# A change to a kernel

A Trainium2 kernel in Tile for eight cores. Each change is traced through the code before it is run; then its result is given, and at the end why.

## The inputs

From the reference program:

~~~python
D_MODEL = 1024
BATCH = 1
SEQ = 256
DEPTH = 2
GRID_W = 64
CTX_LEN = 256
EPS = 1e-6
N_HEADS = 8
Q_LORA = 384
KV_LORA = 256
QK_NOPE = 64
QK_ROPE = 32
V_HEAD = 64
ROPE_BASE = 10000.0
Q_BLOCK = 128
ATTN_SCALE = (QK_NOPE + QK_ROPE) ** -0.5
HY_WIDTH = 512
HY_EMB = 17
HY_FILTER_HIDDEN = 64
HY_DECAY_MIN = -math.log(1e-2) / 1.5
HY_DECAY_MAX = -math.log(1e-2) / 0.3
D_FF = 2816
N_EXPERTS = 8
TOP_K = 2
N_DENSE = (DEPTH + 1) // 2
N_MOE = DEPTH // 2
KV_START = Q_LORA
HY_START = KV_START + KV_LORA + QK_ROPE
GATE_START = HY_START + 3 * HY_WIDTH
IN_COLS = GATE_START + 2 * D_MODEL
kernel_name = 'hybrid_mla_hyena_moe_dit_trunk'
~~~

The reference program's inputs, by name, type and shape, before any split over the cores:

~~~text
x: bfloat16 [1, 256, 1024]
c: bfloat16 [1, 1024]
ctx: bfloat16 [1, 256, 1024]
c_ctx: bfloat16 [1024]
w_mod: bfloat16 [2, 1024, 6144]
b_mod: bfloat16 [2, 6144]
norm1_g: bfloat16 [2, 1024]
norm2_g: bfloat16 [2, 1024]
w_in: bfloat16 [2, 1024, 4256]
q_norm_g: bfloat16 [2, 384]
kv_norm_g: bfloat16 [2, 256]
w_uq: bfloat16 [2, 384, 768]
w_uk: bfloat16 [2, 256, 512]
w_uv: bfloat16 [2, 256, 512]
hy_short_w: bfloat16 [2, 3, 1536]
hy_short_b: bfloat16 [2, 1536]
hy_w1: bfloat16 [2, 17, 64]
hy_b1: bfloat16 [2, 64]
hy_w2: bfloat16 [2, 64, 64]
hy_b2: bfloat16 [2, 64]
hy_w3: bfloat16 [2, 64, 1024]
hy_freq: bfloat16 [2, 64]
hy_decay: bfloat16 [2, 2, 512]
hy_bias: bfloat16 [2, 512]
w_br_attn: bfloat16 [2, 512, 1024]
w_br_hy: bfloat16 [2, 512, 1024]
w_out: bfloat16 [2, 1024, 1024]
ffn_w_gate: bfloat16 [1, 1024, 2816]
ffn_w_up: bfloat16 [1, 1024, 2816]
ffn_w_down: bfloat16 [1, 2816, 1024]
moe_router: bfloat16 [1, 1024, 8]
moe_w_gate: bfloat16 [1, 8, 1024, 2816]
moe_w_up: bfloat16 [1, 8, 1024, 2816]
moe_w_down: bfloat16 [1, 8, 2816, 1024]
final_g: bfloat16 [1024]
~~~

## The kernel

This version passes the check below. Parts that the changes do not touch are left out, as marked.

~~~python
import math
import numpy as np
import concourse.bass as bass
from concourse import mybir
BF = mybir.dt.bfloat16
F16 = mybir.dt.float16
F32 = mybir.dt.float32
U32 = mybir.dt.uint32
ACT = mybir.ActivationFunctionType
ALU = mybir.AluOpType
AX = mybir.AxisListType
CORES = ("core_a", "core_b", "hbm")
GROUPS = [list(range(8))]
EPS = 1e-6
D = 1024
def input_shard_spec():
    return {
        "x": (None, CORES, None),
        "ctx": (None, CORES, None),
        "w_uq": (None, None, CORES),
        "w_uk": (None, None, CORES),
        "w_uv": (None, None, CORES),
# ... lines 23 to 31 left out
def _tables():
# ... lines 33 to 56 left out
    col = np.tile(np.arange(64, dtype=f32), 4)
# ... lines 58 to 66 left out
    krow = np.zeros((8, 64, 64), f32)
# ... lines 68 to 100 left out
    t["iota"] = np.tile(np.arange(256, dtype=f32)[None, :], (128, 1))
    t["eye8"] = np.eye(8, dtype=f32)
    return t
def kernel(tc, ins, outs):
    nc = tc.nc
    T = {k: nc.inline_tensor(v, name="tab_" + k) for k, v in _tables().items()}
    spid = nc.sync.partition_id()
    V, S, G, PE = nc.vector, nc.scalar, nc.gpsimd, nc.tensor
    ds = bass.ds
    import contextlib
    stack = contextlib.ExitStack()
    with stack:
        P = stack.enter_context(tc.sbuf_pool(name="p1", bufs=1))
        P2 = stack.enter_context(tc.sbuf_pool(name="p2", bufs=2))
        PS = stack.enter_context(tc.psum_pool(name="psmm", bufs=6))
        PT = stack.enter_context(tc.psum_pool(name="pstr", bufs=2))
        def sb(name, shape, dt=F32, tag=None, pool=P):
            return pool.tile(shape, dt, name=name, tag=tag or name)
        def mm_ps(name, shape=(128, 512)):
            return PS.tile(list(shape), F32, name=name, tag="mm")
        def tr_ps(name, shape, dt=F16):
            return PT.tile(list(shape), dt, name=name, tag="tr")
        adma = nc.scalar.dma_start
        hold = [None]
        def after(ins):
            hold[0] = ins.ins
        def dma(out, in_):
            d = nc.sync.dma_start(out=out, in_=in_)
            if hold[0] is not None:
                tc.add_manual_dep(d.ins, hold[0].name,
                                  mybir.DependencyInfo(mybir.DependencyClass.Sync, mybir.DependencyReason.DATA),
                                  reason="bulk load behind the exchange")
            return d
        rows = sb("rows", [64, 128], BF)
        rowb = sb("rowb", [32, 128], BF)
        adma(out=rows[0:8, :], in_=ins["c"].rearrange("o (k p) -> (o k) p", p=128))
        adma(out=rows[8:16, :], in_=ins["c_ctx"].rearrange("(k p) -> k p", p=128))
        dma(out=rows[16:28, :],
            in_=ins["b_mod"].rearrange("l (j n) -> (l j) n", j=6)[:, ds(spid * 128, 128)])
        id16 = sb("id16", [128, 128], F16)
        adma(out=id16[:], in_=T["ident"][:, :])
        adma(out=rows[28:44, :], in_=ins["norm1_g"].rearrange("l (k p) -> (l k) p", p=128))
        x2 = sb("x2", [128, 512])
        x2b = sb("x2b", [128, 512], BF, tag="tB")
        for s, nm in ((0, "x"), (1, "ctx")):
            for h in range(2):
                adma(out=x2b[h * 64 + s * 32:h * 64 + s * 32 + 32, :],
                     in_=ins[nm][0][:, h * 512:(h + 1) * 512])
        k32 = sb("k32", [128, 392], F32)
        adma(out=k32[:], in_=T["pk32"][:, :])
        adma(out=rowb[0:16, :], in_=ins["norm2_g"].rearrange("l (k p) -> (l k) p", p=128))
        adma(out=rowb[16:22, :], in_=ins["q_norm_g"].rearrange("l (k p) -> (l k) p", p=128))
        adma(out=rowb[22:26, :], in_=ins["kv_norm_g"].rearrange("l (k p) -> (l k) p", p=128))
        ident = id16[:]
        wmods, wlats, whgs, wuqs, wuks, wuvs, wbrs, wouts = {}, {}, {}, {}, {}, {}, {}, {}
        def load_wmod(l, js):
            if l not in wmods:
                wmods[l] = sb("wmod%d" % l, [128, 6, 8, 128], BF, tag="wmod")
            wv = ins["w_mod"][l].rearrange("(k p) n -> p k n", p=128)
            for j in js:
                dma(out=wmods[l][:, j, :, :], in_=wv[:, :, ds(spid * 128 + j * 1024, 128)])
        def load_win(l):
            wv = ins["w_in"][l].rearrange("(k p) n -> p k n", p=128)
            wl = sb("wlat%d" % l, [128, 8, 672], BF, tag="wlat")
            wlats[l] = wl
            return [lambda kk=kk: dma(out=wl[:, kk:kk + 2, :], in_=wv[:, kk:kk + 2, 0:672]) for kk in range(0, 8, 2)]
        def load_whg(l):
            wv = ins["w_in"][l].rearrange("(k p) n -> p k n", p=128)
            wh = sb("whg%d" % l, [128, 8, 448], BF, tag="whg")
            for g in range(3):
                dma(out=wh[:, :, g * 64:(g + 1) * 64],
                    in_=wv[:, :, ds(spid * 64 + 672 + g * 512, 64)])
            for g in range(2):
                dma(out=wh[:, :, 192 + g * 128:192 + (g + 1) * 128],
                    in_=wv[:, :, ds(spid * 128 + 2208 + g * 1024, 128)])
            whgs[l] = wh
        def load_attn(l):
            a = sb("wuqr%d" % l, [128, 3, 96], BF, tag="wuqr")
            dma(out=a[:], in_=ins["w_uq"][l].rearrange("(k p) n -> p k n", p=128))
            b = sb("wukvr%d" % l, [128, 2, 2, 64], BF, tag="wukvr")
            dma(out=b[:, 0], in_=ins["w_uk"][l].rearrange("(k p) n -> p k n", p=128))
            dma(out=b[:, 1], in_=ins["w_uv"][l].rearrange("(k p) n -> p k n", p=128))
            wuqs[l], wuks[l] = a, b
        def load_out(l):
            wb = sb("wbr%d" % l, [128, 8, 128], BF, tag="wbr")
            dma(out=wb[0:64], in_=ins["w_br_attn"][l].rearrange("(r p) n -> p r n", p=64))
            dma(out=wb[64:128], in_=ins["w_br_hy"][l].rearrange("(r p) n -> p r n", p=64))
            wbrs[l] = wb
            wo = sb("wout%d" % l, [128, 8, 1024], BF, tag="wout")
            wv = ins["w_out"][l].rearrange("(k p) n -> p k n", p=128)
            wouts[l] = wo
            return [lambda kk=kk: dma(out=wo[:, kk:kk + 1, :], in_=wv[:, kk:kk + 1, :]) for kk in range(8)]
        load_wmod(0, (1, 0))
        wl0 = load_win(0)
        wl0[0]()
        wl0[1]()
        hp = sb("hp", [64, 8], BF)
        hw1 = sb("hw1", [17, 2, 64], BF)
        hw2 = sb("hw2", [64, 2, 64], BF)
        hw3 = sb("hw3", [64, 2, 2, 64], BF)
        hdec = sb("hdec", [128, 2, 2, 64], BF)
        hbias = sb("hbias", [128, 2, 64], BF)
        hsw = sb("hsw", [8, 3, 64], BF)
        adma(out=hw1[:], in_=ins["hy_w1"].rearrange("l k n -> k l n"))
        adma(out=hw2[:], in_=ins["hy_w2"].rearrange("l k n -> k l n"))
        for i, nm in enumerate(("hy_b1", "hy_b2", "hy_freq")):
            G.dma_start(out=hp[:, 2 * i:2 * i + 2], in_=ins[nm].rearrange("l k -> k l"),
                        allow_slow_non_contiguous=True)
        zf = sb("zf", [17, 256], F32)
        adma(out=zf[:], in_=T["zfeat"][:, :])
        for l in range(2):
            dma(out=hw3[:, l], in_=ins["hy_w3"][l].rearrange("k (f c) -> k f c", f=2)[:, :, ds(spid * 64, 64)])
            dma(out=hdec[:, l], in_=ins["hy_decay"][l][:, ds(spid * 64, 64)].partition_broadcast(128))
            dma(out=hbias[:, l], in_=ins["hy_bias"][l][ds(spid * 64, 64)].partition_broadcast(128))
        dma(out=hsw[0:6], in_=ins["hy_short_w"].rearrange("l j (g c) -> (l j) g c", g=3)[:, :, ds(spid * 64, 64)])
        dma(out=hsw[6:8], in_=ins["hy_short_b"].rearrange("l (g c) -> l g c", g=3)[:, :, ds(spid * 64, 64)])
        krow = sb("krow", [128, 64], F32)
        dma(out=krow[64:128, :], in_=T["krow"][:, :, :].rearrange("c a b -> (c a) b")[ds(spid * 64, 64), :])
        k16 = sb("k16", [128, 672], F16)
        dftm = sb("dftm", [128, 2, 512], F16)
        idftm = sb("idftm", [128, 4, 256], F16)
        ropeq = sb("ropeq", [128, 256], F32)
        bgrow = sb("bgrow", [1, 2, 2, 128], BF)
# ... lines 224 to 229 left out
        rtr = sb("rtr", [128, 8, 8], BF)
        fing = sb("fing", [128, 256], BF)
        def load_hyena_consts():
            dma(out=dftm[:], in_=T["dft"][:, :, :])
            dma(out=idftm[:], in_=T["idft"][:, :, :])
        def load_ffn():
            for kk in range(0, 8, 4):
                dma(out=fg[:, kk:kk + 4, 0:352], in_=fgv[:, kk:kk + 4, :])
                dma(out=fg[:, kk:kk + 4, 352:704], in_=fuv[:, kk:kk + 4, :])
        def load_ffn_down():
            for i in range(2):
                dma(out=fd[:, i, :], in_=ins["ffn_w_down"][0][i * 128:(i + 1) * 128, :])
            dma(out=fd[0:96, 2, :], in_=ins["ffn_w_down"][0][256:352, :])
        def load_moe_small():
            dma(out=iota[:], in_=T["iota"][:, :])
            dma(out=selc[:], in_=T["eye8"][:, :].rearrange("a b -> (a b)")[ds(spid * 8, 8)].partition_broadcast(128))
            dma(out=rtr[:], in_=ins["moe_router"][0].rearrange("(k p) e -> p k e", p=128))
            for q in range(4):
                dma(out=fing[q * 32:(q + 1) * 32, :], in_=ins["final_g"][q * 256:(q + 1) * 256].partition_broadcast(32))
        moe_q = []
        def moe_load(n):
            for _ in range(n):
                if moe_q:
                    moe_q.pop(0)()
        prm = sb("prm", [128, 44], F32)
        prb = sb("prb", [128, 26], F32)
        pst = tr_ps("prm_ps", [128, 72], BF)
        ident_b = sb("ident_b", [128, 128], BF)
        V.tensor_copy(ident_b[:], ident)
        PE.transpose(pst[:, 0:44], rows[0:44, :], ident_b[0:44, 0:44])
        V.tensor_copy(prm[:], pst[:, 0:44])
        silc = sb("silc", [128, 8, 2], F16)
        S.activation(silc[:].rearrange("p k s -> p s k"),
                     pst[:, 0:16].rearrange("p (s k) -> p s k", s=2), ACT.Silu)
        psb = tr_ps("prb_ps", [128, 72], BF)
        PE.transpose(psb[:, 0:26], rowb[0:26, :], ident_b[0:26, 0:26])
        V.tensor_copy(prb[:], psb[:, 0:26])
        def n1g(l):
            return prm[:, 28 + l * 8:36 + l * 8]
        def n2g(l):
            return prb[:, l * 8:(l + 1) * 8]
        cw_vx = sb("cw_vx", [128, 8], F32)
        cw_x0 = sb("cw_x0", [64, 8], F32)
        def conv_params():
            pst = tr_ps("cw_ps", [128, 16], BF)
            PE.transpose(pst[:, 0:8], hsw[:].rearrange("a g c -> a (g c)")[:, 0:128], ident_b[0:8, 0:8])
            PE.transpose(pst[0:64, 8:16], hsw[:].rearrange("a g c -> a (g c)")[:, 128:192], ident_b[0:8, 0:8])
            V.tensor_copy(cw_vx[:], pst[:, 0:8])
            V.tensor_copy(cw_x0[:], pst[0:64, 8:16])
        modt, grow = {}, {}
        def send(cc, sem, out, in_, pattern, sizes=None, kind="repeat"):
            return cc.remote_dma_broadcast_einops(out, in_, remote_sem=sem, sizes=sizes, **{kind: pattern})
        def mod_cols(l, parts):
            js = [j for p_ in parts for j in ((0, 1), (3, 4))[p_]]
            ps = mm_ps("ad_ps", (128, 8))
            n = len(js)
            mine = sb("admine%d%d" % (l, parts[0]), [128, n, 2], F32)
            for i, j in enumerate(js):
                for k in range(8):
                    PE.matmul(ps[:, 2 * i:2 * i + 2], lhsT=wmods[l][:, j, k, :], rhs=silc[:, k, :],
                              start=(k == 0), stop=(k == 7))
            for i, j in enumerate(js):
                last = V.tensor_scalar(mine[:, i, :], ps[:, 2 * i:2 * i + 2],
                                       prm[:, 16 + l * 6 + j:17 + l * 6 + j],
                                       1.0 if i % 2 == 1 else 0.0, ALU.add, ALU.add)
            ev = sb("adall%d%d" % (l, parts[0]), [128, 8, 2 * n], F32)
            return mine[:].rearrange("p a b -> p (a b)"), ev, last
        def mod_use(l, parts, ev):
            evv = ev[:].rearrange("p k (a i s) -> p k a i s", a=len(parts), i=2)
            for a, part in enumerate(parts):
                A = sb("moda%d%d" % (l, part), [128, 8, 2], F32)
                g = n1g(l) if part == 0 else n2g(l)
                V.tensor_tensor(A[:], evv[:, :, a, 1, :], g.unsqueeze(2).to_broadcast([128, 8, 2]), ALU.mult)
                modt[l, part] = (A, evv[:, :, a])
        def mod_rows(l):
            ps = mm_ps("gr_ps", (2, 256))
            ones2 = k16[0:1, 448:450]
            for i, j in enumerate((2, 5)):
                for k in range(8):
                    PE.matmul(ps[:, i * 128:(i + 1) * 128], lhsT=silc[:, k, :], rhs=wmods[l][:, j, k, :],
                              start=(k == 0), stop=False)
                PE.matmul(ps[:, i * 128:(i + 1) * 128], lhsT=ones2, rhs=bgrow[0:1, l, i, :],
                          start=False, stop=True)
            mine = sb("grmine%d" % l, [2, 256], F16)
            V.tensor_copy(mine[:], ps[:])
            return mine, sb("grall", [2, 8, 256], F16, tag="mr4")
# ... lines 316 to 336 left out
        def allgather(out, in_, pattern, sizes=None):
            with tc.collective(replica_groups=GROUPS, shared_outs=[out], sems=1) as cc:
                (recv,) = cc.sems
                inc = cc.remote_dma_broadcast_einops(out, in_, remote_sem=recv, repeat=pattern, sizes=sizes)
                cc.wait_inc(recv, inc, acquire=[out])
        def alltoall(out, in_, pattern, sizes=None):
            with tc.collective(replica_groups=GROUPS, shared_outs=[out], sems=1) as cc:
                (recv,) = cc.sems
                inc = cc.remote_dma_broadcast_einops(out, in_, remote_sem=recv, rearrange=pattern, sizes=sizes)
                cc.wait_inc(recv, inc, acquire=[out])
        filt = {}
        hpf = sb("hpf", [64, 6], F32)
        V.tensor_copy(hpf[:], hp[:, 0:6])
        hw1f = sb("hw1f", [17, 2, 64], F32)
        V.tensor_copy(hw1f[:], hw1[:])
        hw2f = sb("hw2f", [64, 2, 64], F32)
        V.tensor_copy(hw2f[:], hw2[:])
        def sin_of(fb, src_ps, b, fr, nm):
            MAG = 12582912.0
            a = fb[0:64, 0:256]
            V.tensor_scalar(a, src_ps, b, fr, ALU.add, ALU.mult)
            n_ = fb[0:64, 256:512]
            V.tensor_scalar(n_, a, 1.0 / (2 * math.pi), MAG, ALU.mult, ALU.add)
            V.tensor_scalar(n_, n_, MAG, 2 * math.pi, ALU.subtract, ALU.mult)
            V.tensor_tensor(a, a, n_, ALU.subtract)
            V.tensor_scalar(a, a, math.pi, -math.pi, ALU.min, ALU.max)
            o = fb[0:64, 512 + 256 * nm:768 + 256 * nm]
            S.activation(o, a, ACT.Sin)
            return o
        def hyena_filter(l):
            fb = sb("fb%d" % l, [128, 2048], F32, tag="agB")
            ps = mm_ps("f1", (64, 256))
            PE.matmul(ps[:], lhsT=hw1f[:, l, :], rhs=zf[:], start=True, stop=True)
            h1 = sin_of(fb, ps[:], hpf[:, l:l + 1], hpf[:, 4 + l:5 + l], 0)
            ps = mm_ps("f2", (64, 256))
            PE.matmul(ps[:], lhsT=hw2f[:, l, :], rhs=h1, start=True, stop=True)
            h2 = sin_of(fb, ps[:], hpf[:, 2 + l:3 + l], hpf[:, 4 + l:5 + l], 1)
            w3 = fb[0:64, 1024:1152]
            V.tensor_copy(w3, hw3[:, l].rearrange("p a b -> p (a b)"))
            dabs = fb[:, 1152:1280]
            S.activation(dabs, hdec[:, l].rearrange("p a b -> p (a b)"), ACT.Abs)
            kk = fb[:, 1280:1536].rearrange("p (a b) -> p a b", a=2)
            for i in range(2):
                S.activation(kk[:, i, :], dabs, ACT.Exp, scale=k32[:, 387 + i:388 + i])
            ps = mm_ps("f3", (128, 256))
            for i in range(2):
                PE.matmul(ps[:, i * 128:(i + 1) * 128], lhsT=h2[:, i * 128:(i + 1) * 128], rhs=w3,
                          start=True, stop=True)
            V.tensor_tensor(fb[:, 1280:1536], fb[:, 1280:1536], ps[:], ALU.mult)
            V.memset(kk[0:1, 0, 64:128], 0.0)
            ka = fb[:, 1536:1792]
            S.activation(ka, fb[:, 1280:1536], ACT.Abs)
            ps = mm_ps("f4", (128, 128))
            for i in range(2):
                PE.matmul(ps[:], lhsT=k32[:, 256:384], rhs=ka[:, i * 128:(i + 1) * 128],
                          start=(i == 0), stop=(i == 1))
            rn = fb[:, 1792:1856]
            rn1 = fb[:, 1856:1984]
            V.tensor_copy(rn1, ps[:])
            V.tensor_tensor(rn, rn1[:, 0:64], rn1[:, 64:128], ALU.add)
            V.reciprocal(rn, rn)
            V.tensor_tensor(kk.rearrange("p i (f c) -> p (i f) c", f=2),
                            kk.rearrange("p i (f c) -> p (i f) c", f=2),
                            rn.unsqueeze(1).to_broadcast([128, 4, 64]), ALU.mult)
            sd = sb("sd", [128, 2, 2, 64], F16, tag="sd")
            kv = kk.rearrange("p i (f c) -> p i f c", f=2)
            V.tensor_tensor(sd[:, 0], kv[:, :, 0, :], kv[:, :, 1, :], ALU.add)
            V.tensor_tensor(sd[:, 1], kv[:, :, 0, :], kv[:, :, 1, :], ALU.subtract)
            ps = mm_ps("f5", (128, 320))
            for ft in range(4):
                for i in range(2):
                    PE.matmul(ps[:, ft * 64:(ft + 1) * 64], lhsT=dftm[:, i, ft * 128:(ft + 1) * 128],
                              rhs=sd[:, 0 if ft < 2 else 1, i, :], start=(i == 0), stop=(i == 1))
            for i in range(2):
                PE.matmul(ps[0:1, 256:320], lhsT=dftm[:, i, 256:257], rhs=sd[:, 0, i, :],
                          start=(i == 0), stop=(i == 1))
            p1 = sb("fp1_%d" % l, [128, 2, 64], F32)
            p2 = sb("fp2_%d" % l, [128, 2, 64], F32)
            p4 = sb("fp4_%d" % l, [128, 2, 64], F32)
            V.tensor_tensor(p1[:], ps[:, 0:128].rearrange("p (a c) -> p a c", a=2),
                            hbias[:, l].unsqueeze(1).to_broadcast([128, 2, 64]), ALU.add)
            V.tensor_copy(p2[:], ps[:, 128:256].rearrange("p (a c) -> p a c", a=2))
            V.memset(p2[0:1, 0, :], 0.0)
            V.tensor_copy(p4[:], p1[:])
            V.tensor_tensor(p4[0:1, 0, :], ps[0:1, 256:320], hbias[0:1, l], ALU.add)
            filt[l] = (p1, p2, p4)
        I32 = mybir.dt.int32
        def rsqrt4(src, eps, nm):
            w = sb("rq" + nm, [128, 8], F32, tag="rq", pool=P2)
            x, x4, y, t, z, t2, z2 = (w[:, i:i + 1] for i in range(7))
            V.tensor_scalar(x, src, eps, None, ALU.add)
            V.tensor_scalar(x4, src, eps, 0.25, ALU.add, ALU.mult)
            V.tensor_scalar(y.bitcast(I32), x.bitcast(I32), -0.5, float(0x5F3759DF), ALU.mult, ALU.add)
            V.scalar_tensor_tensor(t, y, x, y, ALU.mult, ALU.mult)
            V.scalar_tensor_tensor(z, t, -3.0, y, ALU.add, ALU.mult)
            V.scalar_tensor_tensor(t2, z, x4, z, ALU.mult, ALU.mult)
            V.scalar_tensor_tensor(z2, t2, -3.0, z, ALU.add, ALU.mult)
            return z2
        def row_rstd(xt, width, pair, nm):
            junk = sb("junk", [128, 512], BF, tag="tA")
            ss = sb("ss" + nm, [128, 1], F32)
            S.activation(junk[:, 0:width], xt, ACT.Square, accum_out=ss[:])
            ps = mm_ps("ss_ps", (128, 1))
            PE.matmul(ps[:], lhsT=pair, rhs=ss[:], start=True, stop=True)
            return rsqrt4(ps[:], D * EPS, nm)
        def norm_T(l, part, streams, nm):
            r = row_rstd(x2[:], 512, k32[:, 0:128], nm)
            xn = sb("xn", [128, 512], F16, tag="xn")
# ... lines 445 to 459 left out
        attw = {}
        def attn_weights(l):
            wq = sb("wqx%d" % l, [128, 3, 128], F16, tag="wqx")
            for j in range(3):
                g = prb[:, 16 + l * 3 + j:17 + l * 3 + j]
                V.tensor_scalar(wq[:, j, 0:96], wuqs[l][:, j, :], g, None, ALU.mult)
            V.tensor_copy(wq[:, :, 96:112], wq[:, :, 80:96])
            V.tensor_copy(wq[:, :, 112:128], wq[:, :, 64:80])
            wkv = sb("wkv%d" % l, [128, 2, 2, 64], F16, tag="wkv")
            for j in range(2):
                g = prb[:, 22 + l * 2 + j:23 + l * 2 + j]
                V.tensor_scalar(wkv[:, :, j, :], wuks[l][:, :, j, :], g, None, ALU.mult)
            attw[l] = (wq, wkv)
        def mixer(l, w):
            nq = 2 if l == 0 else 1
            TW = 64 if l == 0 else 32
            NT = 8 * TW
            W = nq * 256
            hT = sb("hT%d" % l, [128, 8, 8, TW], F16, tag="agA")
            LT = sb("LT%d" % l, [128, 8, 384], F16, tag="agL")
# ... lines 480 to 524 left out
            def proj(c0, m):
                ps = mm_ps("proj")
                for k in range(8):
                    PE.matmul(ps[0:m, 0:W], lhsT=wh[:, k, c0:c0 + m], rhs=hTv[:, k],
                              start=(k == 0), stop=(k == 7))
                return ps
# ... lines 531 to 543 left out
            OC = sb("OC%d" % l, [128, 8, W], F16, tag="agB")
# ... lines 545 to 553 left out
            for ft in range(4):
                for hf in range(2):
                    PE.matmul(fp[:, ft, 0:nq, :], lhsT=dftm[:, hf, ft * 128:(ft + 1) * 128],
                              rhs=zz[:, hf, 0:nq, :], start=(hf == 0), stop=(hf == 1))
            p1, p2, p4 = filt[l]
            YY = sb("YY", [128, 4, 2, 64], F16, tag="YY")
            ta = sb("ya", [128, 2, 2, 64], F32, tag="ya")
            tb = sb("yb", [128, 2, 2, 64], F32, tag="yb")
            tc_ = sb("yc", [128, 2, 2, 64], F32, tag="tA")
            def bc(p_):
                return p_[:].unsqueeze(2).to_broadcast([128, 2, nq, 64])
            fr, fi = fp[:, 0:2, 0:nq], fp[:, 2:4, 0:nq]
            V.tensor_tensor(ta[:, :, 0:nq], fr, bc(p1), ALU.mult)
            V.tensor_tensor(tb[:, :, 0:nq], fi, bc(p2), ALU.mult)
            V.tensor_tensor(tc_[:, :, 0:nq], fr, bc(p2), ALU.mult)
            G.tensor_tensor(YY[:, 0:2, 0:nq], ta[:, :, 0:nq], tb[:, :, 0:nq], ALU.subtract)
            td = sb("yd", [128, 2, 2, 64], F32, tag="sg")
            V.tensor_tensor(td[:, :, 0:nq], fi, bc(p4), ALU.mult)
            V.tensor_tensor(YY[:, 2:4, 0:nq], tc_[:, :, 0:nq], td[:, :, 0:nq], ALU.add)
            yp = mm_ps("yp", (64, 2, 256))
# ... lines 574 to 688 left out
        wgu = {}
        wdt = {}
        nxt = [0, 0]
        def queue_group(t_):
            g = nxt[0]
            nxt[0] += 1
            wgu[g] = t_
            for a, wv in ((0, wgv), (1, wuv_)):
                for kk in (0, 4):
                    moe_q.append(lambda a=a, wv=wv, kk=kk: dma(
                        out=t_[:, a, kk:kk + 4], in_=wv[:, kk:kk + 4, g * 256:(g + 1) * 256]))
        def queue_down(t_, n):
            for i in range(n):
                f = nxt[1]
                if f >= 22:
                    return
                nxt[1] += 1
                wdt[f] = t_[:, i * 1024:(i + 1) * 1024]
                moe_q.append(lambda f=f: dma(out=wdt[f], in_=wdv[:, f, :]))
        def gview(ap):
            return ap.rearrange("p (a k n) -> p a k n", a=2, k=8)
        mine, ev, last = mod_cols(0, (0,))
        V.tensor_copy(x2[:], x2b[:])
        allgather(ev[:], mine, "R p f -> S p R f")
        mod_use(0, (0,), ev)
        after(last)
        wl0[2]()
        wl0[3]()
        load_whg(0)
        conv_params()
        def l0_hT(i_):
            after(i_)
            load_attn(0)
            load_hyena_consts()
            dma(out=k16[:], in_=T["pk16"][:, :])
            dma(out=ropeq[:], in_=T["ropeq"][:, :])
        def l0_LT(i_):
            after(i_)
            load_wmod(0, (2, 3, 4, 5))
            for l in range(2):
                dma(out=bgrow[:, l], in_=ins["b_mod"][l:l + 1].rearrange("o (j n) -> o j n", j=6)[:, 2:6:3, ds(spid * 128, 128)])
            wo0.extend(load_out(0))
            hyena_filter(0)
            attn_weights(0)
        wo0 = []
        def l0_hy(i_):
            after(i_)
            for f in wo0[0:4]:
                f()
        def l0_att(i_):
            after(i_)
            for f in wo0[4:8]:
                f()
        def l0_mR(i_):
            after(i_)
            load_ffn()
            load_ffn_down()
        def l0_mod():
            a = mod_cols(0, (1,))
            b = mod_rows(0)
            return a, b
        def l0_moduse(m):
            mod_use(0, (1,), m[0][1])
            rows_use(0, m[1][1])
# ... lines 753 to 761 left out
        load_wmod(1, (1, 0, 2, 3, 4, 5))
        for f in load_win(1):
            f()
        load_whg(1)
        load_attn(1)
        wo1 = load_out(1)
        load_moe_small()
        for g in range(4):
            queue_group(gview(sb("wgu%d" % g, [128, 4096], BF)[:]))
        moe_load(6)
        act = sb("fact", [128, 3, 4, 8, 16], BF, tag="th")
        for ft in range(3):
            m = 128 if ft < 2 else 96
            pg = mm_ps("pg")
            pu = mm_ps("pu")
            for kh in range(2):
                for o_, ps in ((0, pg), (352, pu)):
                    for k in range(kh * 4, kh * 4 + 4):
                        PE.matmul(ps[0:m], lhsT=fg[:, k, o_ + ft * 128:o_ + ft * 128 + m], rhs=h2T[:, :, k, :],
                                  start=(k == 0), stop=(k == 7))
            sg = sb("sg", [128, 512], F32, tag="sg")
            S.activation(sg[0:m], pg[0:m], ACT.Silu)
            V.tensor_tensor(act[0:m, ft].rearrange("p i r t -> p r i t"),
                            sg[0:m].rearrange("p (r i t) -> p r i t", r=8, i=4),
                            pu[0:m].rearrange("p (r i t) -> p r i t", r=8, i=4), ALU.mult)
        y0 = sb("y0", [128, 4, 2, 512], BF, tag="y0")
        YR = sb("YR", [128, 4, 2, 512], BF, tag="agC")
        fo = mm_ps("fo")
        cc_ = tc.collective(replica_groups=GROUPS, shared_outs=[YR[:]], sems=2)
# ... lines 791 to 807 left out
        for f in wo1:
            f()
        moe_load(2)
        mine, ev, last = mod_cols(1, (0, 1))
        grm, gre = mod_rows(1)
        with tc.collective(replica_groups=GROUPS, shared_outs=[ev[:], gre[:]], sems=1) as cc:
            inc = send(cc, cc.sems[0], ev[:], mine, "R p f -> S p R f")
            inc += send(cc, cc.sems[0], gre[:], grm[:], "R p f -> S p R f")
            cc.wait_inc(cc.sems[0], inc, acquire=[ev[:], gre[:]])
        hyena_filter(1)
        attn_weights(1)
        for h in range(2):
            for i in range(4):
                PE.matmul(fo[h * 64:(h + 1) * 64, :], lhsT=k16[:, i * 64:64 + i * 64], rhs=YR[:, i, h, :],
                          start=(i == 0), stop=(i == 3), tile_position=(0, h * 64))
        tmp = sb("rtmp", [128, 512], F32, tag="tA")
        V.tensor_tensor(tmp[:], fo[:], grow[0][1][:], ALU.mult)
        V.tensor_tensor(x2[:], x2[:], tmp[:], ALU.add)
        mod_use(1, (0, 1), ev)
        rows_use(1, gre)
# ... lines 828 to 833 left out
        queue_down(sb("wd_ffnd", [128, 3072], BF, tag="ffnd")[:], 3)
        def l1_hT(i_):
            after(i_)
            moe_load(4)
        def l1_LT(i_):
            after(i_)
            moe_load(8)
            t_ = sb("wd_wlat", [128, 5120], BF, tag="wlat")
            queue_group(gview(t_[:, 0:4096]))
            queue_down(t_[:, 4096:5120], 1)
        def l1_hy(i_):
            after(i_)
            moe_load(8)
            for q in range(4):
                h = q // 2
                V.tensor_copy(x1[q * 32:(q + 1) * 32, :], x2[h * 64:h * 64 + 32, (q % 2) * 256:(q % 2 + 1) * 256])
        def l1_att(i_):
            after(i_)
            queue_down(sb("wd_whg", [128, 3072], BF, tag="whg")[:], 3)
            queue_group(gview(sb("wgu7", [128, 4096], BF, tag="agA")[:]))
            queue_group(gview(sb("wgu9", [128, 4096], BF, tag="y0")[:]))
            moe_load(6)
        def l1_mR(i_):
            after(i_)
            moe_load(6)
# ... lines 859 to 864 left out
        XA = sb("XA", [128, 2, 1024], F16, tag="mr4")
        CM = sb("CM", [128, 2, 8], F32)
# ... lines 867 to 933 left out
        yo = [sb("yo0", [128, 2, 512], BF, tag="idftm"), sb("yo1", [128, 2, 512], BF, tag="x2")]
        def moe_hidden(s0, n, nm):
            oh = sb("oh", [128, 2, 96], F16, tag="oh")
            ohw = sb("ohw", [128, 2, 96], F16, tag="ohw")
# ... lines 938 to 966 left out
            return ohT, ma
        def moe_down(ohT, ma, n, h, add):
            ys = sb("ys", [128, 1024], F16, tag="dftm")
            hsl = slice(h * 512, (h + 1) * 512)
            ps = mm_ps("md")
            for f in range(22):
                PE.matmul(ps[0:n], lhsT=ma[:, f, 0:n], rhs=wdt[f][:, hsl], start=(f == 0), stop=(f == 21))
            S.activation(ys[0:n, hsl], ps[0:n], ACT.Copy)
            for i in range(2):
                ps = mm_ps("mo")
                PE.matmul(ps[:], lhsT=ohT[0:n, i, :], rhs=ys[0:n, hsl], start=True, stop=True)
                V.tensor_tensor(yo[h][:, i, :], yo[h][:, i, :], ps[:], ALU.add)
# ... lines 979 to 991 left out
        MR = sb("MR", [128, 2, 1024], BF, tag="mr4")
# ... lines 993 to 1008 left out
        OA = sb("OA", [128, 2, 1024], BF, tag="mr4")
# ... lines 1010 to 1020 left out
~~~

## The check

Each version is built for the chip and then run in the instruction-level simulator with its race detector on. The run must end, and the outputs must be finite and agree with the reference within bounds. A version can fail by a data race, a semaphore race, a deadlock, NaN or inf, wrong values, a read of memory that it has not written, or a refusal by the build. The simulator fills memory that was never written with NaN and refuses most reads of bytes that still belong to an earlier tile. Tile gives a tile its slot at its first write; tiles of one tag take their slots in the order in which the code first writes them, while other ready work may be reordered; a deadlock over slots is found when the kernel is built.

## Change 1, to the kernel above

~~~diff
--- before.py
+++ after.py
@@ -124,34 +124,51 @@
         hold = [None]
         def after(ins):
             hold[0] = ins.ins
-        def dma(out, in_):
+        flight = []
+        def dma(out, in_, depth=4):
             d = nc.sync.dma_start(out=out, in_=in_)
+            sync = mybir.DependencyInfo(mybir.DependencyClass.Sync, mybir.DependencyReason.DATA)
             if hold[0] is not None:
-                tc.add_manual_dep(d.ins, hold[0].name,
-                                  mybir.DependencyInfo(mybir.DependencyClass.Sync, mybir.DependencyReason.DATA),
-                                  reason="bulk load behind the exchange")
+                tc.add_manual_dep(d.ins, hold[0].name, sync, reason="bulk load behind the exchange")
+            if len(flight) >= depth:
+                tc.add_manual_dep(d.ins, flight[-depth].name, sync, reason="few loads in flight")
+            flight.append(d.ins)
             return d
+        warm = sb("warm", [1, 8], F32)
+        V.memset(warm[:], 0.0)
+        S.activation(warm[:, 0:1], warm[:, 1:2], ACT.Silu)
+        def table(func, ins):
+            with tc.issue_after(ins.ins):
+                S.activation(warm[:, 2:3], warm[:, 1:2], func)
+        gdma = nc.gpsimd.dma_start
         rows = sb("rows", [64, 128], BF)
         rowb = sb("rowb", [32, 128], BF)
         adma(out=rows[0:8, :], in_=ins["c"].rearrange("o (k p) -> (o k) p", p=128))
         adma(out=rows[8:16, :], in_=ins["c_ctx"].rearrange("(k p) -> k p", p=128))
-        dma(out=rows[16:28, :],
-            in_=ins["b_mod"].rearrange("l (j n) -> (l j) n", j=6)[:, ds(spid * 128, 128)])
+        nc.sync.dma_start(out=rows[16:28, :],
+                          in_=ins["b_mod"].rearrange("l (j n) -> (l j) n", j=6)[:, ds(spid * 128, 128)])
         id16 = sb("id16", [128, 128], F16)
         adma(out=id16[:], in_=T["ident"][:, :])
-        adma(out=rows[28:44, :], in_=ins["norm1_g"].rearrange("l (k p) -> (l k) p", p=128))
+        gdma(out=rows[28:44, :], in_=ins["norm1_g"].rearrange("l (k p) -> (l k) p", p=128))
+        for i, nm in enumerate(("hy_b1", "hy_b2", "hy_freq")):
+            gdma(out=rows[44 + i:45 + i, :], in_=ins[nm].rearrange("(o l) k -> o (l k)", o=1))
+        hw1 = sb("hw1", [17, 2, 64], BF)
+        adma(out=hw1[:], in_=ins["hy_w1"].rearrange("l k n -> k l n"))
+        zf = sb("zf", [17, 256], F32)
+        adma(out=zf[:], in_=T["zfeat"][:, :])
+        hw2 = sb("hw2", [128, 64], BF)
+        adma(out=hw2[:], in_=ins["hy_w2"].rearrange("l k n -> (l k) n"))
         x2 = sb("x2", [128, 512])
         x2b = sb("x2b", [128, 512], BF, tag="tB")
         for s, nm in ((0, "x"), (1, "ctx")):
             for h in range(2):
-                adma(out=x2b[h * 64 + s * 32:h * 64 + s * 32 + 32, :],
+                gdma(out=x2b[h * 64 + s * 32:h * 64 + s * 32 + 32, :],
                      in_=ins[nm][0][:, h * 512:(h + 1) * 512])
+        gdma(out=rowb[0:16, :], in_=ins["norm2_g"].rearrange("l (k p) -> (l k) p", p=128))
+        gdma(out=rowb[16:22, :], in_=ins["q_norm_g"].rearrange("l (k p) -> (l k) p", p=128))
+        gdma(out=rowb[22:26, :], in_=ins["kv_norm_g"].rearrange("l (k p) -> (l k) p", p=128))
+        ident = id16[:]
         k32 = sb("k32", [128, 392], F32)
-        adma(out=k32[:], in_=T["pk32"][:, :])
-        adma(out=rowb[0:16, :], in_=ins["norm2_g"].rearrange("l (k p) -> (l k) p", p=128))
-        adma(out=rowb[16:22, :], in_=ins["q_norm_g"].rearrange("l (k p) -> (l k) p", p=128))
-        adma(out=rowb[22:26, :], in_=ins["kv_norm_g"].rearrange("l (k p) -> (l k) p", p=128))
-        ident = id16[:]
         wmods, wlats, whgs, wuqs, wuks, wuvs, wbrs, wouts = {}, {}, {}, {}, {}, {}, {}, {}
         def load_wmod(l, js):
             if l not in wmods:
@@ -167,13 +184,11 @@
         def load_whg(l):
             wv = ins["w_in"][l].rearrange("(k p) n -> p k n", p=128)
             wh = sb("whg%d" % l, [128, 8, 448], BF, tag="whg")
-            for g in range(3):
-                dma(out=wh[:, :, g * 64:(g + 1) * 64],
-                    in_=wv[:, :, ds(spid * 64 + 672 + g * 512, 64)])
-            for g in range(2):
-                dma(out=wh[:, :, 192 + g * 128:192 + (g + 1) * 128],
-                    in_=wv[:, :, ds(spid * 128 + 2208 + g * 1024, 128)])
             whgs[l] = wh
+            return ([lambda g=g: dma(out=wh[:, :, g * 64:(g + 1) * 64],
+                                     in_=wv[:, :, ds(spid * 64 + 672 + g * 512, 64)]) for g in range(3)]
+                    + [lambda g=g: dma(out=wh[:, :, 192 + g * 128:192 + (g + 1) * 128],
+                                       in_=wv[:, :, ds(spid * 128 + 2208 + g * 1024, 128)]) for g in (1, 0)])
         def load_attn(l):
             a = sb("wuqr%d" % l, [128, 3, 96], BF, tag="wuqr")
             dma(out=a[:], in_=ins["w_uq"][l].rearrange("(k p) n -> p k n", p=128))
@@ -191,33 +206,27 @@
             wouts[l] = wo
             return [lambda kk=kk: dma(out=wo[:, kk:kk + 1, :], in_=wv[:, kk:kk + 1, :]) for kk in range(8)]
         load_wmod(0, (1, 0))
+        dma(out=k32[:], in_=T["pk32"][:, :])
+        hw3 = sb("hw3", [128, 2, 64], BF)
+        hdec = sb("hdec", [128, 2, 2, 64], BF)
+        hbias = sb("hbias", [128, 2, 64], BF)
+        hsw = sb("hsw", [8, 3, 64], BF)
+        for l in range(2):
+            dma(out=hw3[l * 64:(l + 1) * 64], in_=ins["hy_w3"][l].rearrange("k (f c) -> k f c", f=2)[:, :, ds(spid * 64, 64)])
+            dma(out=hdec[:, l], in_=ins["hy_decay"][l][:, ds(spid * 64, 64)].partition_broadcast(128))
+        dftm = sb("dftm", [128, 2, 512], F16)
         wl0 = load_win(0)
         wl0[0]()
         wl0[1]()
-        hp = sb("hp", [64, 8], BF)
-        hw1 = sb("hw1", [17, 2, 64], BF)
-        hw2 = sb("hw2", [64, 2, 64], BF)
-        hw3 = sb("hw3", [64, 2, 2, 64], BF)
-        hdec = sb("hdec", [128, 2, 2, 64], BF)
-        hbias = sb("hbias", [128, 2, 64], BF)
-        hsw = sb("hsw", [8, 3, 64], BF)
-        adma(out=hw1[:], in_=ins["hy_w1"].rearrange("l k n -> k l n"))
-        adma(out=hw2[:], in_=ins["hy_w2"].rearrange("l k n -> k l n"))
-        for i, nm in enumerate(("hy_b1", "hy_b2", "hy_freq")):
-            G.dma_start(out=hp[:, 2 * i:2 * i + 2], in_=ins[nm].rearrange("l k -> k l"),
-                        allow_slow_non_contiguous=True)
-        zf = sb("zf", [17, 256], F32)
-        adma(out=zf[:], in_=T["zfeat"][:, :])
-        for l in range(2):
-            dma(out=hw3[:, l], in_=ins["hy_w3"][l].rearrange("k (f c) -> k f c", f=2)[:, :, ds(spid * 64, 64)])
-            dma(out=hdec[:, l], in_=ins["hy_decay"][l][:, ds(spid * 64, 64)].partition_broadcast(128))
-            dma(out=hbias[:, l], in_=ins["hy_bias"][l][ds(spid * 64, 64)].partition_broadcast(128))
-        dma(out=hsw[0:6], in_=ins["hy_short_w"].rearrange("l j (g c) -> (l j) g c", g=3)[:, :, ds(spid * 64, 64)])
-        dma(out=hsw[6:8], in_=ins["hy_short_b"].rearrange("l (g c) -> l g c", g=3)[:, :, ds(spid * 64, 64)])
         krow = sb("krow", [128, 64], F32)
-        dma(out=krow[64:128, :], in_=T["krow"][:, :, :].rearrange("c a b -> (c a) b")[ds(spid * 64, 64), :])
+        def load_mixer_small():
+            dma(out=krow[64:128, :], in_=T["krow"][:, :, :].rearrange("c a b -> (c a) b")[ds(spid * 64, 64), :])
+            for l in range(2):
+                dma(out=hbias[:, l], in_=ins["hy_bias"][l][ds(spid * 64, 64)].partition_broadcast(128))
+            dma(out=hsw[0:6], in_=ins["hy_short_w"].rearrange("l j (g c) -> (l j) g c", g=3)[:, :, ds(spid * 64, 64)])
+            dma(out=hsw[6:8], in_=ins["hy_short_b"].rearrange("l (g c) -> l g c", g=3)[:, :, ds(spid * 64, 64)])
+            dma(out=dftm[:], in_=T["dft"][:, :, :])
         k16 = sb("k16", [128, 672], F16)
-        dftm = sb("dftm", [128, 2, 512], F16)
         idftm = sb("idftm", [128, 4, 256], F16)
         ropeq = sb("ropeq", [128, 256], F32)
         bgrow = sb("bgrow", [1, 2, 2, 128], BF)
@@ -230,7 +239,6 @@
         rtr = sb("rtr", [128, 8, 8], BF)
         fing = sb("fing", [128, 256], BF)
         def load_hyena_consts():
-            dma(out=dftm[:], in_=T["dft"][:, :, :])
             dma(out=idftm[:], in_=T["idft"][:, :, :])
         def load_ffn():
             for kk in range(0, 8, 4):
@@ -251,19 +259,20 @@
             for _ in range(n):
                 if moe_q:
                     moe_q.pop(0)()
-        prm = sb("prm", [128, 44], F32)
+        prm = sb("prm", [128, 47], F32)
         prb = sb("prb", [128, 26], F32)
         pst = tr_ps("prm_ps", [128, 72], BF)
         ident_b = sb("ident_b", [128, 128], BF)
         V.tensor_copy(ident_b[:], ident)
-        PE.transpose(pst[:, 0:44], rows[0:44, :], ident_b[0:44, 0:44])
-        V.tensor_copy(prm[:], pst[:, 0:44])
+        PE.transpose(pst[:, 0:47], rows[0:47, :], ident_b[0:47, 0:47])
+        V.tensor_copy(prm[:], pst[:, 0:47])
         silc = sb("silc", [128, 8, 2], F16)
         S.activation(silc[:].rearrange("p k s -> p s k"),
                      pst[:, 0:16].rearrange("p (s k) -> p s k", s=2), ACT.Silu)
-        psb = tr_ps("prb_ps", [128, 72], BF)
-        PE.transpose(psb[:, 0:26], rowb[0:26, :], ident_b[0:26, 0:26])
-        V.tensor_copy(prb[:], psb[:, 0:26])
+        def late_params():
+            psb = tr_ps("prb_ps", [128, 72], BF)
+            PE.transpose(psb[:, 0:26], rowb[0:26, :], ident_b[0:26, 0:26])
+            V.tensor_copy(prb[:], psb[:, 0:26])
         def n1g(l):
             return prm[:, 28 + l * 8:36 + l * 8]
         def n2g(l):
@@ -345,81 +354,82 @@
                 inc = cc.remote_dma_broadcast_einops(out, in_, remote_sem=recv, rearrange=pattern, sizes=sizes)
                 cc.wait_inc(recv, inc, acquire=[out])
         filt = {}
-        hpf = sb("hpf", [64, 6], F32)
-        V.tensor_copy(hpf[:], hp[:, 0:6])
-        hw1f = sb("hw1f", [17, 2, 64], F32)
-        V.tensor_copy(hw1f[:], hw1[:])
-        hw2f = sb("hw2f", [64, 2, 64], F32)
-        V.tensor_copy(hw2f[:], hw2[:])
+        hw1f = sb("hw1f", [17, 128], F32)
+        hw2f = sb("hw2f", [128, 128], F32)
+        G.memset(hw2f[:], 0.0)
         def sin_of(fb, src_ps, b, fr, nm):
             MAG = 12582912.0
-            a = fb[0:64, 0:256]
+            a = fb[:, 0:256]
             V.tensor_scalar(a, src_ps, b, fr, ALU.add, ALU.mult)
-            n_ = fb[0:64, 256:512]
+            n_ = fb[:, 256:512]
             V.tensor_scalar(n_, a, 1.0 / (2 * math.pi), MAG, ALU.mult, ALU.add)
             V.tensor_scalar(n_, n_, MAG, 2 * math.pi, ALU.subtract, ALU.mult)
             V.tensor_tensor(a, a, n_, ALU.subtract)
             V.tensor_scalar(a, a, math.pi, -math.pi, ALU.min, ALU.max)
-            o = fb[0:64, 512 + 256 * nm:768 + 256 * nm]
+            o = fb[:, 512 + 256 * nm:768 + 256 * nm]
             S.activation(o, a, ACT.Sin)
             return o
-        def hyena_filter(l):
-            fb = sb("fb%d" % l, [128, 2048], F32, tag="agB")
-            ps = mm_ps("f1", (64, 256))
-            PE.matmul(ps[:], lhsT=hw1f[:, l, :], rhs=zf[:], start=True, stop=True)
-            h1 = sin_of(fb, ps[:], hpf[:, l:l + 1], hpf[:, 4 + l:5 + l], 0)
-            ps = mm_ps("f2", (64, 256))
-            PE.matmul(ps[:], lhsT=hw2f[:, l, :], rhs=h1, start=True, stop=True)
-            h2 = sin_of(fb, ps[:], hpf[:, 2 + l:3 + l], hpf[:, 4 + l:5 + l], 1)
-            w3 = fb[0:64, 1024:1152]
-            V.tensor_copy(w3, hw3[:, l].rearrange("p a b -> p (a b)"))
-            dabs = fb[:, 1152:1280]
-            S.activation(dabs, hdec[:, l].rearrange("p a b -> p (a b)"), ACT.Abs)
-            kk = fb[:, 1280:1536].rearrange("p (a b) -> p a b", a=2)
+        def hyena_filters():
+            fb = sb("fb", [128, 2048], F32, tag="agB")
+            V.tensor_copy(hw1f[:], hw1[:].rearrange("p l n -> p (l n)"))
+            for l in range(2):
+                V.tensor_copy(hw2f[l * 64:(l + 1) * 64, l * 64:(l + 1) * 64], hw2[l * 64:(l + 1) * 64, :])
+            ps = mm_ps("f1", (128, 256))
+            PE.matmul(ps[:], lhsT=hw1f[:], rhs=zf[:], start=True, stop=True)
+            h1 = sin_of(fb, ps[:], prm[:, 44:45], prm[:, 46:47], 0)
+            ps = mm_ps("f2", (128, 256))
+            PE.matmul(ps[:], lhsT=hw2f[:], rhs=h1, start=True, stop=True)
+            h2 = sin_of(fb, ps[:], prm[:, 45:46], prm[:, 46:47], 1)
+            w3 = fb[:, 1024:1152]
+            V.tensor_copy(w3, hw3[:].rearrange("p a b -> p (a b)"))
+            dabs = fb[:, 512:768].rearrange("p (l n) -> p l n", l=2)
+            S.activation(dabs, hdec[:].rearrange("p l a b -> p l (a b)"), ACT.Abs)
+            kf = fb[:, 1152:1664]
+            kk = kf.rearrange("p (l i n) -> p l i n", l=2, i=2)
             for i in range(2):
-                S.activation(kk[:, i, :], dabs, ACT.Exp, scale=k32[:, 387 + i:388 + i])
-            ps = mm_ps("f3", (128, 256))
+                S.activation(kk[:, :, i, :], dabs, ACT.Exp, scale=k32[:, 387 + i:388 + i])
+            for l in range(2):
+                ps = mm_ps("f3", (128, 256))
+                for i in range(2):
+                    PE.matmul(ps[:, i * 128:(i + 1) * 128], lhsT=h2[l * 64:(l + 1) * 64, i * 128:(i + 1) * 128],
+                              rhs=w3[l * 64:(l + 1) * 64, :], start=True, stop=True)
+                V.tensor_tensor(kk[:, l], kk[:, l], ps[:].rearrange("p (i n) -> p i n", i=2), ALU.mult)
+            V.memset(kk[0:1, :, 0, 64:128], 0.0)
+            ka = fb[:, 0:512]
+            S.activation(ka, kf, ACT.Abs)
+            kav = ka.rearrange("p (l i n) -> p l i n", l=2, i=2)
+            ps = mm_ps("f4", (128, 2, 128))
             for i in range(2):
-                PE.matmul(ps[:, i * 128:(i + 1) * 128], lhsT=h2[:, i * 128:(i + 1) * 128], rhs=w3,
-                          start=True, stop=True)
-            V.tensor_tensor(fb[:, 1280:1536], fb[:, 1280:1536], ps[:], ALU.mult)
-            V.memset(kk[0:1, 0, 64:128], 0.0)
-            ka = fb[:, 1536:1792]
-            S.activation(ka, fb[:, 1280:1536], ACT.Abs)
-            ps = mm_ps("f4", (128, 128))
-            for i in range(2):
-                PE.matmul(ps[:], lhsT=k32[:, 256:384], rhs=ka[:, i * 128:(i + 1) * 128],
-                          start=(i == 0), stop=(i == 1))
-            rn = fb[:, 1792:1856]
-            rn1 = fb[:, 1856:1984]
-            V.tensor_copy(rn1, ps[:])
-            V.tensor_tensor(rn, rn1[:, 0:64], rn1[:, 64:128], ALU.add)
+                PE.matmul(ps[:], lhsT=k32[:, 256:384], rhs=kav[:, :, i, :], start=(i == 0), stop=(i == 1))
+            rn1 = fb[:, 1664:1920].rearrange("p (l f c) -> p l f c", l=2, f=2)
+            rn = fb[:, 1920:2048].rearrange("p (l c) -> p l c", l=2)
+            V.tensor_copy(rn1, ps[:].rearrange("p l (f c) -> p l f c", f=2))
+            V.tensor_tensor(rn, rn1[:, :, 0], rn1[:, :, 1], ALU.add)
             V.reciprocal(rn, rn)
-            V.tensor_tensor(kk.rearrange("p i (f c) -> p (i f) c", f=2),
-                            kk.rearrange("p i (f c) -> p (i f) c", f=2),
-                            rn.unsqueeze(1).to_broadcast([128, 4, 64]), ALU.mult)
-            sd = sb("sd", [128, 2, 2, 64], F16, tag="sd")
-            kv = kk.rearrange("p i (f c) -> p i f c", f=2)
-            V.tensor_tensor(sd[:, 0], kv[:, :, 0, :], kv[:, :, 1, :], ALU.add)
-            V.tensor_tensor(sd[:, 1], kv[:, :, 0, :], kv[:, :, 1, :], ALU.subtract)
-            ps = mm_ps("f5", (128, 320))
+            k4 = kf.rearrange("p (l m c) -> p l m c", l=2, m=4)
+            V.tensor_tensor(k4, k4, rn.unsqueeze(2).to_broadcast([128, 2, 4, 64]), ALU.mult)
+            sd = sb("sd", [128, 2, 2, 2, 64], F16)
+            kv = kf.rearrange("p (l i f c) -> p (l i) f c", l=2, i=2, f=2)
+            for q, op in enumerate((ALU.add, ALU.subtract)):
+                V.tensor_tensor(sd[:, q].rearrange("p l i c -> p (l i) c"), kv[:, :, 0, :], kv[:, :, 1, :], op)
+            ps = mm_ps("f5", (128, 4, 2, 64))
             for ft in range(4):
                 for i in range(2):
-                    PE.matmul(ps[:, ft * 64:(ft + 1) * 64], lhsT=dftm[:, i, ft * 128:(ft + 1) * 128],
-                              rhs=sd[:, 0 if ft < 2 else 1, i, :], start=(i == 0), stop=(i == 1))
+                    PE.matmul(ps[:, ft], lhsT=dftm[:, i, ft * 128:(ft + 1) * 128],
+                              rhs=sd[:, 0 if ft < 2 else 1, :, i, :], start=(i == 0), stop=(i == 1))
+            pn = mm_ps("f6", (1, 2, 64))
             for i in range(2):
-                PE.matmul(ps[0:1, 256:320], lhsT=dftm[:, i, 256:257], rhs=sd[:, 0, i, :],
-                          start=(i == 0), stop=(i == 1))
-            p1 = sb("fp1_%d" % l, [128, 2, 64], F32)
-            p2 = sb("fp2_%d" % l, [128, 2, 64], F32)
-            p4 = sb("fp4_%d" % l, [128, 2, 64], F32)
-            V.tensor_tensor(p1[:], ps[:, 0:128].rearrange("p (a c) -> p a c", a=2),
-                            hbias[:, l].unsqueeze(1).to_broadcast([128, 2, 64]), ALU.add)
-            V.tensor_copy(p2[:], ps[:, 128:256].rearrange("p (a c) -> p a c", a=2))
-            V.memset(p2[0:1, 0, :], 0.0)
-            V.tensor_copy(p4[:], p1[:])
-            V.tensor_tensor(p4[0:1, 0, :], ps[0:1, 256:320], hbias[0:1, l], ALU.add)
-            filt[l] = (p1, p2, p4)
+                PE.matmul(pn[:], lhsT=dftm[:, i, 256:257], rhs=sd[:, 0, :, i, :], start=(i == 0), stop=(i == 1))
+            p1 = sb("fp1", [128, 2, 2, 64], F32)
+            p2 = sb("fp2", [128, 2, 2, 64], F32)
+            p4 = sb("fp4", [128, 2, 2, 64], F32)
+            V.tensor_tensor(p1[:], ps[:, 0:2], hbias[:].unsqueeze(1).to_broadcast([128, 2, 2, 64]), ALU.add)
+            V.tensor_copy(p2[:], ps[:, 2:4])
+            V.memset(p2[0:1, 0], 0.0)
+            G.tensor_copy(p4[:], p1[:])
+            V.tensor_tensor(p4[0:1, 0], pn[:], hbias[0:1], ALU.add)
+            for l in range(2):
+                filt[l] = (p1[:, :, l, :], p2[:, :, l, :], p4[:, :, l, :])
         I32 = mybir.dt.int32
         def rsqrt4(src, eps, nm):
             w = sb("rq" + nm, [128, 8], F32, tag="rq", pool=P2)
@@ -561,7 +571,7 @@
             tb = sb("yb", [128, 2, 2, 64], F32, tag="yb")
             tc_ = sb("yc", [128, 2, 2, 64], F32, tag="tA")
             def bc(p_):
-                return p_[:].unsqueeze(2).to_broadcast([128, 2, nq, 64])
+                return p_.unsqueeze(2).to_broadcast([128, 2, nq, 64])
             fr, fi = fp[:, 0:2, 0:nq], fp[:, 2:4, 0:nq]
             V.tensor_tensor(ta[:, :, 0:nq], fr, bc(p1), ALU.mult)
             V.tensor_tensor(tb[:, :, 0:nq], fi, bc(p2), ALU.mult)
@@ -707,17 +717,26 @@
                 moe_q.append(lambda f=f: dma(out=wdt[f], in_=wdv[:, f, :]))
         def gview(ap):
             return ap.rearrange("p (a k n) -> p a k n", a=2, k=8)
+        for g in range(4):
+            queue_group(gview(sb("wgu%d" % g, [128, 4096], BF)[:]))
         mine, ev, last = mod_cols(0, (0,))
         V.tensor_copy(x2[:], x2b[:])
         allgather(ev[:], mine, "R p f -> S p R f")
         mod_use(0, (0,), ev)
+        hyena_filters()
+        late_params()
+        conv_params()
         after(last)
         wl0[2]()
         wl0[3]()
-        load_whg(0)
-        conv_params()
+        load_mixer_small()
+        wh0 = load_whg(0)
+        for f in wh0[0:3]:
+            f()
         def l0_hT(i_):
             after(i_)
+            for f in wh0[3:5]:
+                f()
             load_attn(0)
             load_hyena_consts()
             dma(out=k16[:], in_=T["pk16"][:, :])
@@ -728,13 +747,15 @@
             for l in range(2):
                 dma(out=bgrow[:, l], in_=ins["b_mod"][l:l + 1].rearrange("o (j n) -> o j n", j=6)[:, 2:6:3, ds(spid * 128, 128)])
             wo0.extend(load_out(0))
-            hyena_filter(0)
-            attn_weights(0)
+            moe_load(4)
+            with tc.issue_after(i_.ins):
+                attn_weights(0)
         wo0 = []
         def l0_hy(i_):
             after(i_)
             for f in wo0[0:4]:
                 f()
+            moe_load(2)
         def l0_att(i_):
             after(i_)
             for f in wo0[4:8]:
@@ -762,13 +783,12 @@
         load_wmod(1, (1, 0, 2, 3, 4, 5))
         for f in load_win(1):
             f()
-        load_whg(1)
+        for f in load_whg(1):
+            f()
         load_attn(1)
         wo1 = load_out(1)
         load_moe_small()
-        for g in range(4):
-            queue_group(gview(sb("wgu%d" % g, [128, 4096], BF)[:]))
-        moe_load(6)
+        moe_load(4)
         act = sb("fact", [128, 3, 4, 8, 16], BF, tag="th")
         for ft in range(3):
             m = 128 if ft < 2 else 96
@@ -780,10 +800,11 @@
                         PE.matmul(ps[0:m], lhsT=fg[:, k, o_ + ft * 128:o_ + ft * 128 + m], rhs=h2T[:, :, k, :],
                                   start=(k == 0), stop=(k == 7))
             sg = sb("sg", [128, 512], F32, tag="sg")
-            S.activation(sg[0:m], pg[0:m], ACT.Silu)
-            V.tensor_tensor(act[0:m, ft].rearrange("p i r t -> p r i t"),
+            si = S.activation(sg[0:m], pg[0:m], ACT.Silu)
+            acti = V.tensor_tensor(act[0:m, ft].rearrange("p i r t -> p r i t"),
                             sg[0:m].rearrange("p (r i t) -> p r i t", r=8, i=4),
                             pu[0:m].rearrange("p (r i t) -> p r i t", r=8, i=4), ALU.mult)
+        table(ACT.Exp, si)
         y0 = sb("y0", [128, 4, 2, 512], BF, tag="y0")
         YR = sb("YR", [128, 4, 2, 512], BF, tag="agC")
         fo = mm_ps("fo")
@@ -814,8 +835,8 @@
             inc = send(cc, cc.sems[0], ev[:], mine, "R p f -> S p R f")
             inc += send(cc, cc.sems[0], gre[:], grm[:], "R p f -> S p R f")
             cc.wait_inc(cc.sems[0], inc, acquire=[ev[:], gre[:]])
-        hyena_filter(1)
-        attn_weights(1)
+        with tc.issue_after(yi.ins):
+            attn_weights(1)
         for h in range(2):
             for i in range(4):
                 PE.matmul(fo[h * 64:(h + 1) * 64, :], lhsT=k16[:, i * 64:64 + i * 64], rhs=YR[:, i, h, :],
~~~

### Trace

1. The diff, hunk by hunk.
 - `dma` gains `flight`, a Sync edge to the load four back. `warm`, `table` and `gdma` are new. `rows` 44 to 46 take hy_b1, hy_b2 and hy_freq. `hw2` becomes [128,64]. Several small loads move to the GpSimd queue.
 - `load_whg` returns five closures.
 - `hw3` becomes [128,2,64]. `hw3` and `hdec` stay loaded at the top. The loads of `krow`, `hbias`, `hsw` and `dftm` move into `load_mixer_small`.
 - `load_hyena_consts` keeps only `idftm`.
 - `prm` grows to 47 columns, and `prb` is filled in `late_params`.
 - `hyena_filter(l)` becomes `hyena_filters()`, both layers in one `fb` (tag agB), with PSUM tiles f1 to f6 (tag mm).
 - `bc` takes an AP.
 - The driver queues wgu0 to wgu3 earlier, calls `hyena_filters`, `late_params` and `conv_params` after `mod_use`, and calls `load_mixer_small` after those.
 - `l0_hT`, `l0_LT` and `l0_hy` load other pieces. `issue_after` wraps `attn_weights`, and `table(ACT.Exp, si)` is added.

2. Can the `flight` edge close a cycle? Load 0 to load 3 get none; load 4 points at load 0 (`flight[-4]` with length 4); load n points at load n-4. Every target is an instruction already traced, as is `hold[0]`. The edges point backwards only, so alone they form no cycle.

3. `warm`: `V.memset(warm[:], 0.0)` covers all 8 columns. The Silu reads column 1 and writes column 0; `table` reads column 1 and writes column 2. Every read has its writer. `si` is a ScalarE instruction, and so is the one that `table` issues behind it.

4. `rows`: 0-8 c, 8-16 c_ctx, 16-28 b_mod, 28-44 norm1_g, 44-47 the three hyena rows. All 47 rows of `rows[0:47, :]` are written before the transpose. The output has 47 bf16 columns, an odd count. The Trainium skill's PSUM page says a 2-byte transpose writes pairs and that an odd last element is paired with zero, so column 47 of `pst` becomes 0. `V.tensor_copy(prm[:], pst[:, 0:47])` stops at 46; column 47 is not read in the printed lines. This closes.

5. Bias mapping: `"(o l) k -> o (l k)"` puts b1[l,k] at column l*64+k, so `prm[:, 44:45]` holds it at that partition. f1 has `lhsT=hw1f[:]` of [17,128], giving output partition l*64+n, which matches. 45 is b2 and 46 the frequency, as the two `sin_of` calls take them.

6. `hw2f` is zeroed by `G.memset`, then its blocks [0:64,0:64] and [64:128,64:128] are copied from `hw2`. The product is block diagonal, so the layers do not mix.

7. f3: for l=0 the operands sit on partitions 0-63, for l=1 on 64-127, lhsT and rhs alike. Could two row tiles write one bank at once? `ps = mm_ps("f3", (128, 256))` is inside the loop over l, so each row tile has its own PSUM tile. That closes it.

8. `fb` columns: a 0-256, n_ 256-512, h1 512-768, h2 768-1024, w3 1024-1152, kf 1152-1664, rn1 1664-1920, rn 1920-2048. `dabs` reuses h1's columns after f2 has read them. `ka` at 0-512 reuses a and n_. The last end is 2048, the width of the tile. f5 takes 4*2*64 = 512 fp32, exactly one bank; its groups are opened and closed one after another on disjoint columns. f6 has its own tile.

9. Who writes the operands of `hyena_filters` before it runs? `hw1`, `zf`, `hw2`, `hw3`, `hdec` and `k32` are loaded at the top. f5 reads `lhsT=dftm[:, i, ft * 128:(ft + 1) * 128]`; f6 reads `dftm[:, i, 256:257]`; p1 reads `hbias[:]`; p4 reads `hbias[0:1]`.

10. The only printed load of `dftm` is now `dma(out=dftm[:], in_=T["dft"][:, :, :])` inside `load_mixer_small`; the copy in `load_hyena_consts` is removed. The loads of `hbias` and `hsw` are inside the same function. Is it called before the reads? The driver reads, in order: `mod_use(0, (0,), ev)`, `hyena_filters()`, `late_params()`, `conv_params()`, `after(last)`, `wl0[2]()`, `wl0[3]()`, `load_mixer_small()`. The call comes after all three readers.

11. Could lines 224-229 hold another load of them? They cannot be seen, but the old code loaded each of these tiles in printed lines, and the diff moves those lines. No printed writer precedes the reads.

12. Could scheduling rescue the order? Tile draws RAW, WAR and WAW edges from the history of accesses as the code makes them. The f5 matmul with ft=0, i=0 is traced when `dftm` has no write, so it gets no edge from the load. The later load is a write after a read and must follow the matmul. The same holds for `hbias` in p1, and for `hsw`, whose 8 rows `conv_params` transposes. A slot is given at the first write, which is still to come. The matmul therefore has no written bytes to read. This is a finding, true on every schedule.

13. The remaining places. `bc(p1)` gets `p1[:, :, l, :]` of [128,2,64], broadcast to [128,2,nq,64]: consistent. `late_params` fills `prb` before `attn_weights` and before `mod_use(0, (1,), ...)`. `wh0[3:5]` are issued in `l0_hT`.

14. The moe queue: four groups make 16 entries. The pops are 4, 2, 4, 2 and 4, which is 16, before `moe_load(8)` in `l1_LT`; the old sums were 6, 2 and 4, which is 12. Four more loads than before have been issued when `l1_LT` ends. `yi` and `wgv` are set in lines left out. Space: `sd` grows by 512 bytes while `hw3` and `hw2` shrink by 384; the growth is small.

15. Weighing: the certain fault is that `dftm`, `hbias` and `hsw` are read by `hyena_filters` and `conv_params` ahead of their loads. In code order the first such read is `dftm` in f5. The forecast is a refused read of memory not yet written. Less likely, the same misorder would surface as a scheduling deadlock or a build refusal, because the tile has no slot at the read.

Verdict before the run: it reads memory that it has not written, or goes out of bounds (chance of passing: 3 in 100).

### Result

The version produced NaN or inf.

~~~text
concourse.bass_interp.WorkerFailure: Worker process crashed during simulation: 1 (exit code 1), 2 (exit code 1), 3 (exit code 1), 4 (exit code 1), 5 (exit code 1), 6 (exit code 1), 7 (exit code 1), 8 (exit code 1)
Worker 1 raised bass_rust.NonfiniteError: cw_ps_280 has 1024 nan elements, 100%
(The other workers' errors are in this exception's `raised`, and on stderr.)
~~~

## Trying a fix

Steps 10 and 12 found it. `cw_ps_280` is the tile of `conv_params`; its 1024 NaN elements are 128 x 8, the output of the first transpose of the unloaded `hsw`. The loads must be traced before all three readers, so the readers move below `load_mixer_small()`.

~~~diff
--- before.py
+++ after.py
@@ -724,11 +724,11 @@
         allgather(ev[:], mine, "R p f -> S p R f")
         mod_use(0, (0,), ev)
-        hyena_filters()
-        late_params()
-        conv_params()
         after(last)
         wl0[2]()
         wl0[3]()
         load_mixer_small()
+        hyena_filters()
+        late_params()
+        conv_params()
         wh0 = load_whg(0)
         for f in wh0[0:3]:
~~~

The reads of `dftm`, `hbias` and `hsw` now follow their writes in the trace, so each gets its edge. The loads wait for `last`, which depends on none of the readers, so no cycle arises. No tile, tag order or space total changes. The remaining risk is a second fault behind the NaN, in the merged filter or the new load edges; the shapes and columns recounted agree, so passing is likely. Chance of passing: 82 in 100.

The patched version passed the check.

The run confirms that the three calls below `load_mixer_small()` suffice, and that no second fault of the merged filter lay behind the NaN; the patched version was not run on a chip. Of the three calls only `hyena_filters` and `conv_params` are readers of the late tiles; `late_params` reads `rowb`, which is loaded at the top, and did not need to move. The patch cures the fault: each read now waits for its load. It keeps the whole change. The filter's last stages and `conv_params` now wait for loads held behind `last`, which their data requires. No other printed place shows the slip.

## Why change 1 failed

The rule that decides it comes from how Tile tracks dependencies and from the check's description: edges come from accesses in code order, and memory that was never written holds NaN.

In the kernel before the change, `hsw` and `hbias` were loaded at the top, and `load_hyena_consts()` in `l0_hT` came before `hyena_filter(0)` in `l0_LT`.

On a chip (not run) the transposes would take leftover SBUF bytes as convolution weights: real harm.

The trace in hindsight. The forecast of a failure through a read of unwritten memory was right, though the run reports it as NaN. Steps 10 and 12 decided it.

Step 15 is false in "The forecast is a refused read of memory not yet written": the transpose's read of the unwritten `hsw` bytes was not refused; they were read as NaN. Step 10 is false in "all three readers": of the three calls it lists between `mod_use(0, (0,), ev)` and `after(last)`, `late_params` reads none of the tiles that `load_mixer_small` loads. Its conclusion stands for the other two. Step 15's "the first such read is `dftm` in f5" holds in code order; the message names the output of the `hsw` transpose, which waits for no chain of filter work.

The result settles that the build accepted the program, so the deadlock or build refusal of step 15 did not occur. Step 11 inferred what the left-out lines hold; for `hsw` the result confirms it. The patched version has neither the `dftm` nor the `hbias` misorder, and its pass bears out the shapes and columns recounted in steps 5 to 8.

To carry over. When loads are moved into a helper, or their consumers are moved earlier, list for each tile the first read in code order and check that the helper's call stands above it. Tile draws no edge that makes a read wait for a load traced after it.
